# A change to a kernel

A Trainium2 kernel in raw Bass. Each change is traced through the code before it is run; then its result is given, and at the end why.

## The inputs

From the reference program:

~~~python
D_MODEL = 1024
BATCH = 1
SEQ = 256
DEPTH = 1
CHUNK = 64
RET_HEADS = 8
RET_QK_DIM = 64
RET_V_DIM = 128
DSA_HEADS = 8
DSA_HEAD_DIM = 64
DSA_KV_LATENT = 128
IDX_HEADS = 8
IDX_DIM = 64
IDX_TOPK = 256
Q_BLOCK = 128
N_BUCKETS = 32
MAX_DISTANCE = 128
N_GROUPS = 4
EXPERTS_PER_GROUP = 4
N_EXPERTS = N_GROUPS * EXPERTS_PER_GROUP
EXPERT_FF = 256
EXPERT_TOPK = 2
MOE_BLOCK = 4096
ROPE_BASE = 10000.0
NORM_EPS = 1e-6
GN_EPS = 1e-5
IN_SPLITS = (RET_HEADS * RET_QK_DIM, RET_HEADS * RET_QK_DIM, RET_HEADS * RET_V_DIM, RET_HEADS * RET_V_DIM,
             DSA_HEADS * DSA_HEAD_DIM, DSA_KV_LATENT, IDX_HEADS * IDX_DIM, IDX_DIM, IDX_HEADS)
D_IN = sum(IN_SPLITS)
MOBA_HEADS = 8
MOBA_HEAD_DIM = 64
MOBA_WIDTH = MOBA_HEADS * MOBA_HEAD_DIM
MOBA_BLOCK = 256
MOBA_TOPK = 3
MOBA_QCHUNK = 128
HGRN_HEADS = 4
HGRN_KDIM = 128
HGRN_VDIM = 128
HGRN_WIDTH = HGRN_HEADS * HGRN_VDIM
HGRN_CHUNK = 64
LOG_DECAY_MASK = -1e4
EXP_CLIP = 30.0
REL_BUCKETS = 32
REL_MAX_DIST = 2048
def setup_inputs(seed=0):
    out = dict(first_inputs(seed))
    for name, value in second_inputs(seed + 1).items():
        if name != "x":
            out[name + "_2"] = value
    return out
def setup_inputs(seed=0):
    import zlib
    import numpy as np
    out = dict(_drawn_inputs(seed))
    spreads = {}
    factors = {'b_ada': 6.07,
     'norm_mix_g': 3.943,
     'ret_gn_g': 7.783,
     'dsa_kv_norm_g': 8.0,
     'rel_bias': 3.607,
     'b_gate': 8.0,
     'norm_ffn_g': 3.242,
     'b_group_router': 8.0,
     'b_expert_router': 8.0,
     'q_norm_gain_2': 8.0,
     'k_norm_gain_2': 8.0,
     'hgrn_out_gain_2': 4.115,
     'rel_bias_2': 5.686}
    for name, (base, spread) in spreads.items():
        noise = np.random.default_rng([zlib.crc32(name.encode()), seed]).standard_normal(out[name].shape)
        drawn = base * np.exp(spread * noise) if base else spread * noise
        out[name] = jnp.asarray(drawn.astype(out[name].dtype))
    for name, factor in factors.items():
        out[name] = (out[name] * factor).astype(out[name].dtype)
    return out
~~~

## The kernel

This version passes the check below. Parts that the changes do not touch are left out, as marked.

~~~python
import math
from contextlib import ExitStack
import numpy as np
import concourse.bass as bass
from concourse import mybir
F32 = mybir.dt.float32
F32R = mybir.dt.float32r
U8 = mybir.dt.uint8
ALU = mybir.AluOpType
ACT = mybir.ActivationFunctionType
AX = mybir.AxisListType
NRAW = 4
# ... lines 13 to 19 left out
class Queue:
    def __init__(self, eng, sem):
        self.eng, self.sem, self.n, self.seen = eng, sem, 0, {}
    def wait(self, *waits):
        for w in waits:
# ... lines 25 to 29 left out
    def __call__(self, fn, *waits):
        self.wait(*waits)
        fn(self.eng).then_inc(self.sem, 1)
        self.n += 1
        return (self.sem, self.n)
class Land:
    def __init__(self, sem):
        self.sem, self.n = sem, 0
    def __call__(self, q, dst, src, *waits):
        q.wait(*waits)
        q.eng.dma_start(dst, src).then_inc(self.sem, 16)
        self.n += 16
        return (self.sem, self.n)
def program(nc, I, out):
    ctx = ExitStack()
    with ctx:
        def sb(name, shape, dt=F32):
            return ctx.enter_context(nc.sbuf_tensor("s_" + name, shape, dt))
        def sem(name):
            return ctx.enter_context(nc.semaphore("q_" + name))
        def land(name):
            return Land(sem("d_" + name))
        PB = [ctx.enter_context(nc.psum_tensor(f"p_{i}", [128, 512], F32)) for i in range(8)]
        PZ, PT, PM = PB[0:4], PB[4:6], PB[6:8]
# ... lines 54 to 56 left out
        Ah, Al = sb("Ah", [128, 8, 256], F32R), sb("Al", [128, 8, 256], F32R)
        Bh, Bl = sb("Bh", [128, 8, 256], F32R), sb("Bl", [128, 8, 256], F32R)
        Ch, Cl = sb("Ch", [128, 4, 256], F32R), sb("Cl", [128, 4, 256], F32R)
        X = sb("X", [128, 2, 1024])
        ZC01 = sb("ZC", [128, 2048])
        ZC = [ZC01[:, 1024 * j:1024 * j + 1024].rearrange("p (t d) -> p t d", t=2) for j in range(2)]
        GS = sb("GS", [128, 2, 2, 1024])
# ... lines 64 to 69 left out
        YR = sb("YR", [128, 2048])
# ... lines 71 to 79 left out
        mc = sb("mc", [128, 2, 16])
        mcols = sb("mcols", [128, 4, 8])
        ones = sb("ones", [128, 128])
        mhalf = sb("mhalf", [128, 32])
        st = sb("st", [128, 512])
# ... lines 85 to 96 left out
        pe, act, dve = Queue(nc.tensor, sem("pe")), Queue(nc.scalar, sem("act")), Queue(nc.vector, sem("dve"))
        pool, sp = Queue(nc.gpsimd, sem("pool")), Queue(nc.sync, sem("sp"))
# ... lines 99 to 104 left out
        zfree = [[], []]
# ... lines 106 to 113 left out
        lo_pool = [1 << 30]
# ... lines 115 to 125 left out
        def split_more(upto=1 << 30):
            while splitting[0] and count["split"] < min(count["load"], upto):
                i = count["split"]
                if count["hl"] >= count["used"] + NHL:
                    return
                r = raw[:, i % NRAW, :]
                s = count["hl"] % NHL
                count["hl"] += 1
                count["split"] += 1
                a = act(lambda e, s=s, r=r: e.activation(hi[:, s, :], r, ACT.Copy), raw_tok[i], hl_free[s])
                low = pool if i % lo_pool[0] == lo_pool[0] - 1 else dve
                d = low(lambda e, s=s, r=r: e.tensor_tensor(lo[:, s, :], r, hi[:, s, :].bitcast(F32), ALU.subtract), a)
                split_tok[i] = (s, [a, d])
                raw_release(i, d)
# ... lines 140 to 166 left out
        def piece(xh, xl, ks, banks, n, first, last, waits, bank_waits, nk=2):
            while None in [waits[k // 2] for k in ks]:
# ... lines 169 to 172 left out
            ts = []
            for tt in range(2):
# ... lines 175 to 180 left out
                ts.append(pe(run, toks, [waits[k // 2] for k in ks], bank_waits[tt]))
# ... lines 182 to 184 left out
        def chunk(xh, xl, waits, n=512, nk=8, pumps=1):
# ... lines 186 to 188 left out
            for h in range(nk // 2):
                t = piece(xh, xl, range(2 * h, 2 * h + 2), banks, n, h == 0, h == nk // 2 - 1, waits, [zfree[b], zfree[b]])
                pump(pumps)
            return b, banks, t
        def ld_cols(wt, c0, c1, k0, nk=2):
            def parts(r):
                v = r.rearrange("p (k n) -> p k n", k=nk)
                src = wt.rearrange("(k p) n -> p k n", p=128)
                return [(v[:, :, 0:c1 - c0], src[:, k0:k0 + nk, c0:c1])]
# ... lines 198 to 234 left out
        for e in range(17):
            if e < 16:
                loads.extend(w13(e, h) for h in range(4))
            if e:
                loads.extend(one_k(I["w_exp_down"][e - 1], k) for k in range(2))
        loads.extend(one_k(I["w_ple_2"], k) for k in range(2))
# ... lines 241 to 281 left out
        t_mh = pool(lambda e: e.memset(mhalf[:, :], -0.5))
# ... lines 283 to 285 left out
        def load_bias(a, *waits):
            toks = []
            for tt in range(2):
# ... lines 289 to 292 left out
                toks.append(one_land(f"bias{a}{tt}")(pool, dst, src, t_scr, *waits))
# ... lines 294 to 319 left out
        sn_free = [None]
        mod_tok = {}
        cols_of = {0: 0, 1: 0, 2: 1, 3: 1, 6: 2, 7: 2, 8: 3, 9: 3}
        def ada_products(bank, *waits):
            n = ada_n[0]
            ada_n[0] += 1
            for hs in ((0,), (1,)) if n < 4 else ((0, 1),):
                def run(e, hs=hs):
                    for h in hs:
                        w = ada_place(2 * n + h).rearrange("p (k n) -> p k n", k=4)
                        for j in range(4):
                            r = e.matmul(bank[32 * j:32 * j + 32, :], CS[:, 4 * h + j, :], w[:, j, :],
                                         start=h == 0, stop=h == 1, tile_position=(0, 32 * j))
                    return r
                t = pe(run, [ada_tok[2 * n + h] for h in hs], t_cs, *waits)
                for h in hs:
                    ada_done[2 * n + h] = t
                ada_more(8 if n < 4 else 20)
            return n, t
        def ada_sum(n, bank, t, sn, *waits):
            if n < 4:
                tc = dve(lambda e: e.tensor_copy(sn, bank[:, :]), t, *waits)
            else:
                tc = act(lambda e: e.activation(sn, bank[:, :], ACT.Copy), t, *waits)
                mfree[0] = [tc]
                yield
            if n in cols_of:
# ... lines 347 to 350 left out
                tp = pe(run, tc, t_blob, *mfree[1])
                m, c = cols_of[n], 4 * (n % 2)
                t = dve(lambda e: e.tensor_reduce(mcols[:, m, c:c + 4], PM[1][:, :].rearrange("p (j g c) -> p j g c", j=4, g=4)[:, :, :, 0],
                                                  AX.X, ALU.add), tp)
            else:
                G, c = (G1 if n < 6 else G2), 512 * (n % 2)
                tp = pe(lambda e: e.matmul(PM[1][:, :], ones[:, :], sn, start=True, stop=True), tc, t_ones, *mfree[1])
                t = dve(lambda e: e.tensor_tensor(G[:, c:c + 512], PM[1][:, :], G[:, c:c + 512], ALU.add), tp, t_g)
            sn_free[0] = tp
            mfree[1] = [t]
            mod_tok[n] = t
        def ada_steps():
            n, t = ada_products(PM[0], mfree[0])
            yield from ada_sum(n, PM[0], t, SN[:, :], sn_free[0])
# ... lines 365 to 367 left out
        def rstd(dst, ssq, n, count, eps, *waits):
            t = pool(lambda e: e.tensor_scalar(dst, ssq, 1.0 / count, eps, ALU.mult, ALU.add), *waits)
            return pool(lambda e: e.tensor_tensor(dst, dst, mhalf[:, 0:n], ALU.pow), t, t_mh)
        def rms_rows(src, dst, scol, *waits):
            out_t = []
            toks = []
            for tt in range(2):
                toks.append(act(lambda e, tt=tt: e.activation(dst[:, tt, :], src[:, tt, :], ACT.Square,
                                                              accum_out=st[:, scol + tt:scol + tt + 1]), *waits))
            r = rstd(st[:, scol + 2:scol + 4], st[:, scol:scol + 2], 2, 1024.0, 1e-6, toks)
            for tt in range(2):
                out_t.append(dve(lambda e, tt=tt: e.tensor_scalar(dst[:, tt, :], src[:, tt, :],
                                                                  st[:, scol + 2 + tt:scol + 3 + tt], None, ALU.mult), r))
            return out_t
        ti = [0]
        def to_cols(src, K, dh, dl, toks, scale=None, bias=None, full=None, after=(), ks=None):
            got = []
            for k0 in ks or range(0, K, 2):
                b = ti[0] % 2
                ti[0] += 1
                def run(e, k0=k0, b=b):
                    for k in range(2):
                        for tt in range(2):
                            r = e.transpose(PT[b][:, 256 * k + 128 * tt:256 * k + 128 * tt + 128],
                                            src(tt, k0 + k), ident)
                    return r
                t = pe(run, toks, t_blob, *tfree[b])
                p2 = PT[b][:, :].rearrange("p (k t) -> p k t", k=2)
                if scale is None:
                    a = act(lambda e, k0=k0, p2=p2: e.activation(dh[:, k0:k0 + 2, :], p2, ACT.Copy), t, *after)
                    d = dve(lambda e, k0=k0, p2=p2: e.tensor_tensor(dl[:, k0:k0 + 2, :], p2,
                                                                   dh[:, k0:k0 + 2, :].bitcast(F32), ALU.subtract), a)
                    tfree[b] = [a, d]
                    got.append([a, d])
                elif full is None:
                    ds = []
                    for k in range(2):
                        a = act(lambda e, k=k: e.activation(dh[:, k0 + k, :], p2[:, k, :], ACT.Copy,
                                                            scale=scale[:, k0 + k:k0 + k + 1]), t, *after)
                    for k in range(2):
                        d = dve(lambda e, k=k: e.scalar_tensor_tensor(
                            out=dl[:, k0 + k, :], in0=p2[:, k, :], scalar=scale[:, k0 + k:k0 + k + 1],
                            in1=dh[:, k0 + k, :].bitcast(F32), op0=ALU.mult, op1=ALU.subtract), a)
                    tfree[b] = [a, d]
                    got.append([a, d])
                else:
                    ds = []
                    for k in range(2):
                        ds.append(dve(lambda e, k=k, k0=k0, p2=p2: e.tensor_scalar(
                            full[:, k0 + k, :], p2[:, k, :], scale[:, k0 + k:k0 + k + 1], bias[:, k0 + k:k0 + k + 1],
                            ALU.mult, ALU.add), t, *after))
                    tfree[b] = ds
                    a = act(lambda e, k0=k0: e.activation(dh[:, k0:k0 + 2, :], full[:, k0:k0 + 2, :], ACT.Copy), ds, *after)
                    d = dve(lambda e, k0=k0: e.tensor_tensor(dl[:, k0:k0 + 2, :], full[:, k0:k0 + 2, :],
                                                            dh[:, k0:k0 + 2, :].bitcast(F32), ALU.subtract), a)
                    got.append([a, d])
            return got
        def later(got, ks, skip, *args, **kw):
            def steps():
                for _ in range(skip):
                    yield
                for k0 in ks:
                    got[k0 // 2] = to_cols(*args, ks=(k0,), **kw)[0]
                    yield
            bg.insert(0, steps())
        def cols_ahead(*args, **kw):
            got = [*to_cols(*args, ks=(0, 2), **kw), None, None]
            later(got, (4, 6), 0, *args, **kw)
            return got
        def turn(src, dst, toks, after, engine=None, scale=None):
            got = []
            for k0 in range(0, 4, 2):
                b = ti[0] % 2
                ti[0] += 1
                def run(e, k0=k0, b=b):
                    for k in range(2):
                        for tt in range(2):
                            r = e.transpose(PT[b][:, 256 * k + 128 * tt:256 * k + 128 * tt + 128],
                                            src[:, tt, 128 * (k0 + k):128 * (k0 + k) + 128], ident)
# ... lines 447 to 449 left out
                if scale is None:
                    t = act(lambda e, k0=k0, p2=p2: e.activation(dst[:, k0:k0 + 2, :], p2, ACT.Copy), t, *after)
                else:
                    t = dve(lambda e, k0=k0, p2=p2: e.tensor_scalar(dst[:, k0:k0 + 2, :], p2, scale, None, ALU.mult), t, *after)
# ... lines 454 to 456 left out
        def copy_z(banks, dst, t, *after):
            a = act(lambda e: e.activation(dst(0), banks[0][:, :], ACT.Copy), t[0], *after)
            d = dve(lambda e: e.tensor_copy(dst(1), banks[1][:, :]), t[1], *after)
            return [a, d]
        def attend(qT, kT, v, bias, O, t_q, t_k, t_v, t_b, o_after):
            res = tk["attend res"] = []
            l_free, p_free = [], []
            for tt in range(2):
# ... lines 465 to 469 left out
                for g in range(2):
# ... lines 471 to 478 left out
                    for par in range(2):
                        d = dve(lambda e, par=par, g=g, Lv=Lv, bv=bv, ns=ns: e.scalar_tensor_tensor(
                            out=Lv[:, 4 * g + par:4 * g + 4:2, :],
                            in0=PM[par][:, :].rearrange("p (h s) -> p h s", h=2)[:, :, 0:ns], scalar=0.125,
                            in1=bv[:, 4 * g + par:4 * g + 4:2, :], op0=ALU.mult, op1=ALU.add), t, t_b, l_free)
# ... lines 484 to 488 left out
                mx = dve(lambda e, Lv=Lv, tt=tt: e.tensor_reduce(st[:, 32 + 8 * tt:40 + 8 * tt], Lv, AX.X, ALU.max), lt)
                nm = dve(lambda e, tt=tt: e.tensor_scalar(st[:, 48 + 8 * tt:56 + 8 * tt], st[:, 32 + 8 * tt:40 + 8 * tt], -1.0, None, ALU.mult), mx)
                ex = []
                for h in range(8):
                    ex.append(act(lambda e, h=h, Lv=Lv, tt=tt: e.activation(
                        Lv[:, h, :], Lv[:, h, :], ACT.Exp, bias=st[:, 48 + 8 * tt + h:49 + 8 * tt + h],
                        accum_out=st[:, 64 + 8 * tt + h:65 + 8 * tt + h]), nm))
                rc = dve(lambda e, tt=tt: e.reciprocal(st[:, 80 + 8 * tt:88 + 8 * tt], st[:, 64 + 8 * tt:72 + 8 * tt]), ex)
# ... lines 497 to 530 left out
                p_free = [t]
                rb = st[:, 80 + 8 * tt:88 + 8 * tt].unsqueeze(2).broadcast_to([128, 8, 64])
                d = dve(lambda e, tt=tt, rb=rb: e.tensor_tensor(
                    O[:, tt, :].rearrange("p (h d) -> p h d", h=8), PM[0][:, :].rearrange("p (h d) -> p h d", h=8), rb, ALU.mult),
                    t, rc, *o_after)
                mfree[0] = [d]
                res.append(d)
                yield
        XR = YR[:, :].rearrange("p (t d) -> p t d", t=2)
        sns = [L[:, 512 * n:512 * n + 512] for n in range(4)]
        tp = [ada_products(PZ[0])]
        t_x = one_land("x")(sp, X[:, :, :], I["x"][0].rearrange("(t p) d -> p t d", p=128))
        tp.append(ada_products(PZ[1]))
        list(ada_sum(tp[0][0], PZ[0], tp[0][1], sns[0]))
        tp.append(ada_products(PZ[2]))
# ... lines 546 to 555 stand in the diff
        mb = VC[:, 47:79].rearrange("p (m c) -> p m c", m=4)
        t_mb = dve(lambda e: e.tensor_tensor(mcols[:, 0:2, :], mcols[:, 0:2, :], mb[:, 0:2, :], ALU.add), mod_tok[0], mod_tok[1], mod_tok[2], mod_tok[3], t_vc)
# ... lines 558 to 567 stand in the diff
            split_more()
            i, s, toks = take()
            wh, wl = wview(s, 4)
            def run(e, h=h, wh=wh, wl=wl):
                for tt in range(2):
                    for j in range(4):
                        k = 4 * h + j
                        r = mm3(e, banks[tt][:, 0:256], Ah[:, k, tt * 128:tt * 128 + 128], Al[:, k, tt * 128:tt * 128 + 128],
                                wh[:, j, :], wl[:, j, :], h == 0 and j == 0, h == 1 and j == 3)
                return r
            t = pe(run, toks, t_u[2 * h:2 * h + 2], zfree[0])
            used(s, t)
        ada_more(20)
        ak = []
        for tt in range(2):
            ak.append(act(lambda e, tt=tt: e.activation(KV[:, tt, :], banks[tt][:, 0:128], ACT.Square, accum_out=st[:, 4 + tt:5 + tt]), t))
        t_r = rstd(st[:, 6:8], st[:, 4:6], 2, 128.0, 1e-6, ak)
        t_kv, t_ik, t_iw = [], [], []
        for tt in range(2):
# ... lines 587 to 589 left out
            t_kv.append(dve(lambda e, tt=tt: e.tensor_scalar(KV[:, tt, :], banks[tt][:, 0:128], st[:, 6 + tt:7 + tt], None, ALU.mult), t, t_r, ak))
        zfree[0] = [*ak, *t_ik, *t_iw, *t_kv]
# ... lines 592 to 600 left out
        def dsa():
# ... lines 602 to 632 left out
            for tt in (1, 0):
                ns = 128 * (tt + 1)
                for g in range(2):
# ... lines 636 to 643 left out
                    for par in range(2):
                        rv = L[:, 512 * par:512 * par + 512].rearrange("p (h s) -> p h s", h=2)[:, :, 0:ns]
                        a = act(lambda e, par=par, rv=rv, ns=ns: e.activation(
                            rv, PM[par][:, :].rearrange("p (h s) -> p h s", h=2)[:, :, 0:ns], ACT.Relu), t, r_free[par], t_u)
                        mfree[par] = [a]
                        for j in range(2):
# ... lines 650 to 654 left out
                            else:
                                d = dve(lambda e, rv=rv, w=w, j=j, tt=tt, ns=ns: e.scalar_tensor_tensor(
                                    out=sc[:, tt, 0:ns], in0=rv[:, j, :], scalar=w, in1=sc[:, tt, 0:ns],
                                    op0=ALU.mult, op1=ALU.add), a, sc_t[tt])
# ... lines 659 to 668 left out
            for tt in (1, 0):
                ns = 128 * (tt + 1)
                d = dve(lambda e, tt=tt, ns=ns: e.scalar_tensor_tensor(
                    out=W[:, 1, tt, 0:ns], in0=sc[:, tt, 0:ns], scalar=64 ** -0.5 * 8 ** -0.5, in1=adm[:, tt, 0:ns],
                    op0=ALU.mult, op1=ALU.add), sc_t[tt])
                for r in range(8):
                    a, bb = W[:, (r + 1) % 2, tt, 0:ns], W[:, r % 2, tt, 0:ns]
                    d = dve(lambda e, a=a: e.max(st[:, 96:104], a), d)
                    d = dve(lambda e, a=a, bb=bb: e.match_replace(bb, st[:, 96:104], a, TAKEN), d)
# ... lines 678 to 681 left out
                sel_t.append(pool(lambda e, bv=bv, tt=tt, ns=ns: e.tensor_tensor(
                    bv, bv, sc[:, tt, 0:ns].unsqueeze(1).broadcast_to([128, 8, ns]), ALU.add), d, t_bias))
# ... lines 684 to 691 left out
            tk["dsa t_C"] = to_cols(lambda tt, k: DO[:, tt, 128 * k:128 * k + 128], 4, Ch, Cl, t_o)
            yield
        def retention():
# ... lines 695 to 708 left out
            for h2 in range(4):
# ... lines 710 to 735 left out
                for tt in range(2):
                    for j in range(2):
# ... lines 738 to 740 left out
                        s1 = dve(lambda e, c=c, q=q: e.bn_stats(st[:, q:q + 6], PT[0][:, c:c + 128]), t)
                        s2 = dve(lambda e, h=h, tt=tt, q=q: e.bn_aggr(st[:, 256 + 16 * tt + 2 * h:258 + 16 * tt + 2 * h], st[:, q:q + 6]), s1)
# ... lines 743 to 748 left out
            mv = st[:, 256:288].rearrange("p (t h a) -> p t h a", t=2, a=2)
            rs = st[:, 288:304].rearrange("p (t h) -> p t h", t=2)
            t = pool(lambda e: e.tensor_scalar(rs, mv[:, :, :, 1], 1e-5, None, ALU.add), res)
            t = pool(lambda e: e.tensor_tensor(rs, rs, mhalf[:, 0:16].rearrange("p (t h) -> p t h", t=2), ALU.pow), t, t_mh)
# ... lines 753 to 765 left out
            for k0 in range(0, 8, 2):
                t_B.extend(to_cols(lambda tt, k: YO[:, tt, 128 * k:128 * k + 128], 8, Bh, Bl, t_y, g_ret, ks=(k0,)))
# ... lines 768 to 773 left out
        for j, name in enumerate(first_block):
            b, banks, t = chunk(Ah, Al, t_u)
            lo_pool[0] = 2
            if name in ("iq", "dq"):
                z = ZC[0] if name == "iq" else ZC[1]
                ready[name] = copy_z(banks, lambda tt: z[:, tt, :], t)
                zfree[b] = ready[name]
            elif name in ("rq", "rk"):
# ... lines 782 to 791 left out
                for tt in range(2):
# ... lines 793 to 798 left out
                    for a in range(2):
                        ss = rope_s[:, tt, 32 * a:32 * a + 32].unsqueeze(1).broadcast_to([128, 8, 32])
                        ds.append(dve(lambda e, p=p, tmp=tmp, ss=ss, a=a: e.tensor_tensor(tmp[:, :, a, :], p[:, :, 1 - a, :], ss, ALU.mult),
                                      t, t_u, free_zc.get(tt)))
                    d = pool(lambda e, zz=zz, tmp=tmp: e.tensor_tensor(zz, zz, tmp, ALU.add), d0, ds)
                    free_zc[tt] = d
                    got.append(d)
                    zfree[b] = [*zfree[b], d0, *ds] if tt else [d0, *ds]
                ready[name] = got
            elif name in ("rv0", "rv1"):
                c = 512 * (name == "rv1")
                ready[name] = copy_z(banks, lambda tt: RV[:, tt, c:c + 512], t, t_u)
                zfree[b] = ready[name]
            else:
# ... lines 813 to 817 left out
                zfree[b] = fr
            if ada_n[0] < 10:
                ada_chunk()
        def gate(w, n, b, banks, t, bias):
            fr = []
            for tt in range(2):
                z = GS[:, w, tt, 512 * n:512 * n + 512]
                if bias:
                    d = dve(lambda e, tt=tt, z=z: e.tensor_tensor(z, banks[tt][:, :], z, ALU.add), t, t_gs)
                    a = act(lambda e, z=z: e.activation(z, z, ACT.Sigmoid), d)
                else:
                    d = a = act(lambda e, tt=tt, z=z: e.activation(z, banks[tt][:, :], ACT.Sigmoid), t, t_Bm, tk["hgrn qk"])
                fr.append(d)
                t_gate[(w, tt, n)] = a
            zfree[b] = fr
        def branch(w, n, b, banks, t):
            fr = []
            for tt in range(2):
# ... lines 836 to 838 left out
                if w == 0:
                    m = GS[:, 1, tt, 512 * n:512 * n + 512]
                    d = (pool if tt else dve)(lambda e, z=z, m=m: e.tensor_tensor(m, m, z, ALU.add), d, m_tok[(tt, n)])
                m_tok[(tt, n)] = d
            zfree[b] = fr
        t_gs = [one_land(f"gs{tt}{w}")(pool, GS[:, w, tt, :], I["b_gate"][:, 1024 * w:1024 * w + 1024].broadcast_to([128, 1024]),
                                       ada_done[18], ada_done[19]) for w in range(2) for tt in range(2)]
        t_gate, m_tok = {}, {}
        M = GS[:, 1, :, :]
        for w in range(2):
            for n in range(2):
                gate(w, n, *chunk(Ah, Al, t_u), True)
        while "dsa t_C" not in tk:
            pump()
        for n in range(2):
            branch(1, n, *chunk(Ch, Cl, tk["dsa t_C"], nk=4))
        finish()
        ada_after[20], ada_after[21], ada_after[22], ada_after[23] = t_y, (pe.sem, pe.n), tk["retention res"], tk["retention res"]
        ada_more(24)
# ... lines 858 to 864 stand in the diff
        def add_to_x(n, toks):
            return [(pool if tt else dve)(lambda e, tt=tt: e.tensor_tensor(
                X[:, tt, 512 * n:512 * n + 512], X[:, tt, 512 * n:512 * n + 512], ZC[n][:, tt, :], ALU.add), toks[tt]) for tt in range(2)]
        def squares(src, junk, n, c, *waits):
            return [act(lambda e, tt=tt: e.activation(junk[:, tt, 512 * n:512 * n + 512], src[:, tt, 512 * n:512 * n + 512], ACT.Square,
                                                      accum_out=st[:, c + 2 * n + tt:c + 2 * n + tt + 1]), *waits) for tt in range(2)]
        X2 = PP[:, :].rearrange("p (t d) -> p t d", t=2)
        t_h, t_sq = [], []
        for n in range(2):
            b, banks, t = chunk(Ah, Al, t_Bm)
            zfree[b] = gained(G1, n, banks, t, mod_tok[4], mod_tok[5], tk["retention turned"], t_xr)
            got = add_to_x(n, zfree[b])
            t_h += got
            if n:
                list(ada_steps())
            t_sq += squares(X, X2, n, 480, got, tk["retention res"])
        list(ada_steps())
        t = pool(lambda e: e.tensor_tensor(st[:, 8:10], st[:, 480:482], st[:, 482:484], ALU.add), t_sq)
        r = rstd(st[:, 10:12], st[:, 8:10], 2, 1024.0, 1e-6, t)
        t_x2 = [dve(lambda e, tt=tt: e.tensor_scalar(X2[:, tt, :], X[:, tt, :], st[:, 10 + tt:11 + tt], None, ALU.mult), r) for tt in range(2)]
        t_mb = dve(lambda e: e.tensor_tensor(mcols[:, 2:4, :], mcols[:, 2:4, :], mb[:, 2:4, :], ALU.add), mod_tok[6], mod_tok[7], mod_tok[8], mod_tok[9])
        t_m2 = dve(lambda e: e.scalar_tensor_tensor(out=mc[:, 0, 8:16], in0=mcols[:, 3, :], scalar=1.0, in1=g_ffn,
                                                    op0=ALU.add, op1=ALU.mult), t_mb, t_vc)
        uF2 = YR[:, :].rearrange("p (k t) -> p k t", k=8)
        t_u2 = cols_ahead(lambda tt, k: X2[:, tt, 128 * k:128 * k + 128], 8, Bh, Bl, t_x2, mc[:, 0, 8:16], mcols[:, 2, :], uF2,
                       after=[t_m2, t_mb, (pe.sem, pe.n)])
        def router():
# ... lines 892 to 897 left out
            t_rl = dve(lambda e: e.tensor_tensor(rl[:, :, :], PM[0][:, 0:64].rearrange("p (t n) -> p t n", t=2)[:, :, 0:20],
                                                 RB[:, :].unsqueeze(1).broadcast_to([128, 2, 20]), ALU.add), t, t_rb)
            mfree[0] = [t_rl]
            def v2(c, n):
                return st[:, c:c + 2 * n].rearrange("p (t n) -> p t n", t=2)
            def bc(a, n):
                return a.broadcast_to([128, 2, n])
            def first_max(val, n, rev, c, *waits):
                m, k, km, o = v2(c, 1), v2(c + 2, n), v2(c + 2 + 2 * n, 1), v2(c + 4 + 2 * n, n)
                d0 = dve(lambda e: e.tensor_reduce(m, val, AX.X, ALU.max), *waits)
                d = dve(lambda e: e.tensor_tensor(k, val, bc(m, n), ALU.is_equal), d0)
                d = dve(lambda e: e.tensor_tensor(k, k, rev.unsqueeze(1).broadcast_to([128, 2, n]), ALU.mult), d)
                d = dve(lambda e: e.tensor_reduce(km, k, AX.X, ALU.max), d)
# ... lines 911 to 917 left out
            dgs = dve(lambda e: e.tensor_reduce(gs, ge, AX.X, ALU.add), a1)
            big = v2(340, 4)
            d = dve(lambda e: e.tensor_scalar(big, go, 1e30, -1e30, ALU.mult, ALU.add), d)
            em = v2(348, 16)
            d = dve(lambda e: e.tensor_tensor(em.rearrange("p t (g j) -> p t g j", g=4), el.rearrange("p t (g j) -> p t g j", g=4),
                                              big.unsqueeze(3).broadcast_to([128, 2, 4, 4]), ALU.add), d)
            m1, o1, d = first_max(em, 16, rev16, 380, d)
            em2 = v2(448, 16)
            d = dve(lambda e: e.scalar_tensor_tensor(out=em2, in0=o1, scalar=TAKEN, in1=em, op0=ALU.mult, op1=ALU.add), d)
# ... lines 927 to 931 left out
            d = dve(lambda e: e.tensor_reduce(m2, em2, AX.X, ALU.max), t_em2, tk["retention res"])
            d = dve(lambda e: e.tensor_tensor(k2, em2, bc(m2, 16), ALU.is_equal), d)
            d = dve(lambda e: e.tensor_tensor(k2, k2, rev16.unsqueeze(1).broadcast_to([128, 2, 16]), ALU.mult), d)
            d = dve(lambda e: e.tensor_reduce(km2, k2, AX.X, ALU.max), d)
# ... lines 936 to 939 left out
            d = dve(lambda e: e.scalar_tensor_tensor(out=dn, in0=ev, scalar=1.0, in1=gs, op0=ALU.add, op1=ALU.mult), a, dgs)
            d = dve(lambda e: e.reciprocal(wv, dn), d)
            d = dve(lambda e: e.tensor_tensor(o2, o2, bc(ev, 16), ALU.mult), d)
            d = dve(lambda e: e.tensor_tensor(o2, o2, o1, ALU.add), d)
            t_gates = dve(lambda e: e.tensor_tensor(gates[:, :, :], o2, bc(wv, 16), ALU.mult), d)
            return t_gates
        yz = [*zfree[0], *zfree[1]]
        hid_free, c_free = [tk["dsa t_C"], tk["dsa t_C"]], [[], []]
# ... lines 948 to 950 left out
        def up(e_, ts_before):
            got = None
            banks = PM if e_ else PZ[0:2]
            for h in range(4):
                if e_ and h == 1:
                    got = turn_hid((e_ - 1) % 2, ts_before)
                t = piece(Bh, Bl, range(2 * h, 2 * h + 2), banks, 512, h == 0, h == 3, t_u2, mfree if e_ else [zfree[0], zfree[0]])
                pump()
                if e_ == 0 and h == 2:
                    t_gates.append(router())
            hb = e_ % 2
            ts = []
            for tt in range(2):
                a = act(lambda e, tt=tt: e.activation(sg[:, tt, :], banks[tt][:, 0:256], ACT.Silu), t[tt], sg_free[tt])
                d = dve(lambda e, tt=tt: e.scalar_tensor_tensor(
                    out=hid[:, hb, tt, :], in0=banks[tt][:, 256:512], scalar=gates[:, tt, e_:e_ + 1], in1=sg[:, tt, :],
                    op0=ALU.mult, op1=ALU.mult), a, t[tt], t_gates, hid_free[hb])
                sg_free[tt] = d
                if e_:
                    mfree[tt] = [a, d]
                else:
                    yz.extend([a, d])
                ts.append(d)
            return ts, got
        def turn_hid(hb, ts):
            ch, cl = Ch[:, 2 * hb:2 * hb + 2, :], Cl[:, 2 * hb:2 * hb + 2, :]
# ... lines 977 to 983 stand in the diff
                def run(e, k=k, s=s):
                    for tt in range(2):
                        for n in range(2):
                            r = mm3(e, PZ[2 * tt + n][:, :], xh[:, k, 128 * tt:128 * tt + 128], xl[:, k, 128 * tt:128 * tt + 128],
                                    hi[:, s, 512 * n:512 * n + 512], lo[:, s, 512 * n:512 * n + 512], first and k == 0, last and k == 1)
# ... lines 989 to 999 stand in the diff
        t_p = one_land("p")(sp, pr, I["p_2"][0, 0].rearrange("(t p) d -> p t d", p=128), t_h, ada_done[21])
        t_mf = one_land("masks")(sp, G1[:, :], I["masks"], t_h)
# ... lines 1002 to 1015 stand in the diff
        t_gy = [gained(G2, n, [PZ[n], PZ[2 + n]], t, mod_tok[10], mod_tok[11]) for n in range(2)]
        zfree[0] = zfree[1] = [*t_gy[0], *t_gy[1]]
        for n in range(2):
            got = add_to_x(n, t_gy[n])
            t_h += got
            hg = []
            for tt in range(2):
                c = slice(512 * n, 512 * n + 512)
                hg.append((pool if tt else dve)(lambda e, tt=tt, c=c: e.tensor_tensor(
                    X3[:, tt, c], X[:, tt, c], BI[:, 1024:2048][:, c], ALU.mult), got, t_fg, t_u2))
                t_hg[tt].append(hg[tt])
            t_sq += [dve(lambda e, tt=tt, c=c: e.scalar_tensor_tensor(
                out=X4[:, tt, c], in0=X[:, tt, c], scalar=1.0, in1=X[:, tt, c], op0=ALU.mult, op1=ALU.mult,
# ... lines 1029 to 1047 stand in the diff
        t_xf = [act(lambda e, tt=tt: e.activation(X[:, tt, :], X3[:, tt, :], ACT.Copy, scale=st[:, 500 + tt:501 + tt]), r1, t_hg[tt], t_sq, t_h)
                for tt in range(2)]
        def hgrn():
            fA, S = L[:, 0:1024].rearrange("p (h t) -> p h t", h=4), L[:, 1024:2048].rearrange("p (h t) -> p h t", h=4)
            qks = [(PP[:, 0:1024].rearrange("p (h t) -> p h t", h=4), PP[:, 1024:2048].rearrange("p (h t) -> p h t", h=4)),
                   tuple(GS[:, 0, j, :].rearrange("p (h t) -> p h t", h=4) for j in range(2))]
            SC = BI[:, 0:1536].rearrange("p (a h t) -> p a h t", a=3, h=4)
            while "bf" not in ready:
                yield
            tq, tkey, tf = [], [], []
            for nm, z, q in (("bq", ZC[0], tq), ("bf", ZC[1], tkey)):
                for k0 in range(0, 4, 2):
                    b = ti[0] % 2
                    ti[0] += 1
                    def run(e, k0=k0, b=b, z=z):
                        for k in range(2):
                            for tt in range(2):
                                r = e.transpose(PT[b][:, 256 * k + 128 * tt:256 * k + 128 * tt + 128],
                                                z[:, tt, 128 * (k0 + k):128 * (k0 + k) + 128], ident)
# ... lines 1067 to 1069 left out
                    if nm == "bq":
                        a = act(lambda e, k0=k0, p2=p2: e.activation(T1[:, k0:k0 + 2, :], p2, ACT.Silu), t, t_gates)
                        tq.append(a)
                        tfree[b] = [a]
                    else:
                        a = act(lambda e, k0=k0, p2=p2: e.activation(T2[:, k0:k0 + 2, :], p2, ACT.Sigmoid, scale=-1.0), t)
                        a2 = act(lambda e, k0=k0, p2=p2: e.activation(fA[:, k0:k0 + 2, :], p2, ACT.Sigmoid), t, t_x4)
# ... lines 1077 to 1084 left out
            def scaled(lv):
                qs, ks = qks[lv % 2]
                d = dve(lambda e: e.tensor_tensor(qs, T1[:, :, :], fA, ALU.mult), tq, t_A, qk_free[lv % 2], t_x4, t_u3)
                g = pool(lambda e: e.tensor_tensor(ks, T2[:, :, :], S, ALU.mult), tkey, t_Sl, qk_free[lv % 2], t_x4, t_u3)
                return qs, ks, [d, g]
# ... lines 1090 to 1136 left out
            for tt in range(2):
# ... lines 1138 to 1150 left out
                d = dve(lambda e, tt=tt, sq=sq: e.tensor_reduce(st[:, 20 + 4 * tt:24 + 4 * tt], sq.rearrange("p (h d) -> p h d", h=4), AX.X, ALU.add), a)
                r = rstd(st[:, 104 + 4 * tt:108 + 4 * tt], st[:, 20 + 4 * tt:24 + 4 * tt], 4, 128.0, 1e-6, d)
                yield
                d = dve(lambda e, tt=tt, yb=yb: e.tensor_tensor(
                    yb.rearrange("p (h d) -> p h d", h=4), PM[tt][:, :].rearrange("p (h d) -> p h d", h=4),
                    st[:, 104 + 4 * tt:108 + 4 * tt].unsqueeze(2).broadcast_to([128, 4, 128]), ALU.mult), r, t, t_u3)
# ... lines 1157 to 1164 left out
            t_yb.extend(to_cols(lambda tt, k: YB[:, tt, 128 * k:128 * k + 128], 4, Bh[:, 4:8, :], Bl[:, 4:8, :], t, g_hg, after=[t_u3]))
            yield
        def moba():
# ... lines 1168 to 1185 left out
            t_ya.extend(to_cols(lambda tt, k: sgw[:, tt, 128 * k:128 * k + 128], 4, Bh[:, 0:4, :], Bl[:, 0:4, :], t, after=[t_u3]))
# ... lines 1187 to 1193 left out
        lo_pool[0] = 1 << 30
        zcl = [None, None]
        def normed(name, z, got, t_z):
            yield
            c = {"aq": 112, "ak": 32}[name] + 200
            ready[name] = [dve(lambda e, tt=tt: e.tensor_tensor(
                z[:, tt, :].rearrange("p (h d) -> p h d", h=8), z[:, tt, :].rearrange("p (h d) -> p h d", h=8),
                st[:, c + 8 * tt:c + 8 * tt + 8].unsqueeze(2).broadcast_to([128, 8, 64]), ALU.mult), *got[tt], t_z) for tt in range(2)]
        t_silu, t_yb, t_ya = {}, [], []
        names = ["bq", "bf", "bi", "aq", "ak", "bg", "av", "ag", "ga0", "ga1", "gb0", "gb1"]
        for name in names:
            b, banks, t = chunk(Ah, Al, t_u3)
            if name in ("bq", "bf", "bi", "av"):
                z = {"bq": ZC[0], "bf": ZC[1], "bi": BV, "av": AV}[name]
                ready[name] = copy_z(banks, lambda tt: z[:, tt, :], t, t_h, t_x4, t_masks)
                zfree[b] = ready[name]
            elif name in ("bg", "ag"):
# ... lines 1211 to 1213 left out
                zfree[b] = t_silu[name]
            elif name in ("aq", "ak"):
# ... lines 1216 to 1218 left out
                zfree[b] = t_z = copy_z(banks, lambda tt: z[:, tt, :], t, tk["hgrn turned"])
                got = []
                for tt in range(2):
# ... lines 1222 to 1224 left out
                    d = dve(lambda e, sq=sq, c0=c0: e.tensor_reduce(st[:, c0:c0 + 8], sq.rearrange("p (h d) -> p h d", h=8), AX.X, ALU.add), a)
                    zcl[tt] = d
                    r = rstd(st[:, c0 + 200:c0 + 208], st[:, c0:c0 + 8], 8, 64.0, 1e-6, d)
                    got.append((r, a))
                bg.insert(0, normed(name, z, got, t_z))
            else:
                while "hgrn qk" not in tk:
                    pump()
                gate(0 if name[1] == "a" else 1, int(name[2]), b, banks, t, False)
        while len(t_yb) < 2:
            pump()
        for n in range(2):
            branch(1, n, *chunk(Bh[:, 4:8, :], Bl[:, 4:8, :], t_yb, nk=4))
        finish()
# ... lines 1239 to 1245 stand in the diff
        for n in range(2):
            b, banks, t = chunk(Ah, Al, t_Bm)
# ... lines 1248 to 1254 stand in the diff
        for n in range(2):
            b, banks, t = chunk(Bh, Bl, t_hT)
            fr = []
            for tt in range(2):
                z = ZC[n][:, tt, :]
                xs = X[:, tt, 512 * n:512 * n + 512]
                a = act(lambda e, tt=tt, z=z: e.activation(z, banks[tt][:, :], ACT.Sigmoid), t, zc_free[n])
                fr.append(a)
                d = dve(lambda e, tt=tt, z=z, n=n: e.tensor_tensor(z, z, PL[tt][n], ALU.mult), a, t_pl[(tt, n)])
                d = dve(lambda e, z=z, xs=xs: e.tensor_tensor(xs, xs, z, ALU.add), d, t_hT)
                t_out.append(o_land[2 * n + tt](sp, ov[:, tt, 512 * n:512 * n + 512], xs, d))
            zfree[b] = fr
        sp.wait(t_out)
def constants():
    p = np.arange(128)
# ... lines 1270 to 1331 left out
~~~

## The check

Each version is built for the chip and then run in the instruction-level simulator with its race detector on. The run must end, and the outputs must be finite and agree with the reference within bounds. A version can fail by a data race, a semaphore race, a deadlock, NaN or inf, wrong values, a read of memory that it has not written, or a refusal by the build. The simulator fills memory that was never written with NaN and refuses most reads of bytes that still belong to an earlier tile.

## Change 1, to the kernel above

~~~diff
--- before.py
+++ after.py
@@ -546,10 +546,10 @@
         list(ada_sum(tp[1][0], PZ[1], tp[1][1], sns[1]))
         t_xr = rms_rows(X, XR, 0, t_x)
         list(ada_sum(tp[2][0], PZ[2], tp[2][1], sns[2]))
-        tp.append(ada_products(PZ[3]))
         t = pe(lambda e: e.transpose(PT[1][:, 0:71], VR[0:71, :], ident[0:71, 0:71]), t_vr)
         t_vc = dve(lambda e: e.tensor_copy(VC[:, 8:79], PT[1][:, 0:71]), t)
         tfree[1] = [t_vc]
+        tp.append(ada_products(PZ[3]))
         list(ada_sum(tp[3][0], PZ[3], tp[3][1], sns[3]))
         zfree[0] = zfree[1] = [mod_tok[3]]
         load_more()
@@ -558,10 +558,12 @@
         t_m = dve(lambda e: e.scalar_tensor_tensor(out=mc[:, 0, 0:8], in0=mcols[:, 1, :], scalar=1.0, in1=g_mix,
                                                    op0=ALU.add, op1=ALU.mult), t_mb, t_vc)
         splitting[0] = True
-        split_more(2)
         uF = L[:, :].rearrange("p (k t) -> p k t", k=8)
-        t_u = to_cols(lambda tt, k: XR[:, tt, 128 * k:128 * k + 128], 8, Ah, Al, t_xr, mc[:, 0, 0:8], mcols[:, 0, :], uF,
-                      after=[t_m, t_mb, sn_free[0]])
+        t_u = []
+        for k0 in range(0, 8, 2):
+            t_u += to_cols(lambda tt, k: XR[:, tt, 128 * k:128 * k + 128], 8, Ah, Al, t_xr, mc[:, 0, 0:8], mcols[:, 0, :], uF,
+                           after=[t_m, t_mb, sn_free[0]], ks=(k0,))
+            split_more(k0 // 2)
         banks = PZ[0:2]
         zi[0] = 1
         for h in range(2):
@@ -858,7 +860,7 @@
         t_Bm = [None] * 4
         for n in range(2):
             branch(0, n, *chunk(Bh, Bl, t_B))
-            later(t_Bm, (4 * n, 4 * n + 2), 1, lambda tt, k: M[:, tt, 128 * k:128 * k + 128], 8, Ah, Al, [m_tok[(0, n)], m_tok[(1, n)]])
+            later(t_Bm, (4 * n, 4 * n + 2), 1 - n, lambda tt, k: M[:, tt, 128 * k:128 * k + 128], 8, Ah, Al, [m_tok[(0, n)], m_tok[(1, n)]])
         def gained(gain, n, banks, t, *waits):
             return [dve(lambda e, tt=tt: e.tensor_tensor(ZC[n][:, tt, :], gain[:, 512 * n:512 * n + 512], banks[tt][:, :], ALU.mult), t, *waits)
                     for tt in range(2)]
@@ -977,7 +979,7 @@
             got = to_cols(lambda tt, k: hid[:, hb, tt, 128 * k:128 * k + 128], 2, ch, cl, ts, after=c_free[hb])
             hid_free[hb] = got
             return got
-        def rows_piece(xh, xl, waits, bank_waits, first, last):
+        def rows_piece(xh, xl, waits, bank_waits, first, last, between=None):
             for k in range(2):
                 split_more()
                 i, s, toks = take()
@@ -989,11 +991,13 @@
                     return r
                 t = pe(run, toks, waits, *bank_waits)
                 used(s, t)
+                if between and k == 0:
+                    between()
             return t
-        def down(e_, got):
+        def down(e_, got, between=None):
             hb = e_ % 2
             ch, cl = Ch[:, 2 * hb:2 * hb + 2, :], Cl[:, 2 * hb:2 * hb + 2, :]
-            t = rows_piece(ch, cl, got, yz if e_ == 0 else [], e_ == 0, e_ == 15)
+            t = rows_piece(ch, cl, got, yz if e_ == 0 else [], e_ == 0, e_ == 15, between)
             c_free[hb] = [t]
             return t
         pr = L[:, 0:512].rearrange("p (t d) -> p t d", t=2)
@@ -1002,14 +1006,15 @@
         t_fg = one_land("fg")(sp, BI[:, 1024:2048], I["norm_final_g"].rearrange("(a n) -> a n", a=1).broadcast_to([128, 1024]), ada_done[23])
         ts = up(0, None)[0]
         t_masks = dve(lambda e: e.tensor_copy(masks[:, :, :], G1[:, :].rearrange("p (l t) -> p l t", l=8)), t_mf)
-        for e_ in range(16):
-            if e_ < 15:
-                ts, got = up(e_ + 1, ts)
-            else:
-                t_pT = to_cols(lambda tt, k: pr[:, tt, 128 * k:128 * k + 128], 2, Ch, Cl, t_p, after=c_free[0])
-                got = turn_hid(1, ts)
-                lo_pool[0] = 1 << 30
-            t = down(e_, got)
+        last = []
+        def turn_last():
+            last.extend(turn_hid(1, ts))
+            lo_pool[0] = 1 << 30
+        for e_ in range(15):
+            ts, got = up(e_ + 1, ts)
+            down(e_, got, turn_last if e_ == 14 else None)
+        t_pT = to_cols(lambda tt, k: pr[:, tt, 128 * k:128 * k + 128], 2, Ch, Cl, t_p, after=c_free[0])
+        t = down(15, last)
         X3 = PP[:, :].rearrange("p (t d) -> p t d", t=2)
         X4 = YR[:, :].rearrange("p (t d) -> p t d", t=2)
         t_h, t_sq, t_hg = [], [], [[], []]
@@ -1029,19 +1034,19 @@
                 accum_out=st[:, 488 + 2 * n + tt:489 + 2 * n + tt]), got, t_gates) for tt in range(2)]
             t_sq += squares(X3, L[:, :].rearrange("p (t d) -> p t d", t=2), n, 492, hg, t_pT)
         PL = [[G2[:, 0:512], G2[:, 512:1024]], [SN[:, :], sg[:, :, :].rearrange("p a b -> p (a b)")]]
-        t = rows_piece(Ch, Cl, [t_pT], [*zfree[0], *zfree[1]], True, True)
+        t = rows_piece(Ch, Cl, t_pT, [*zfree[0], *zfree[1]], True, True)
         t_pl = {}
         for tt in range(2):
             for n in range(2):
                 t_pl[(tt, n)] = act(lambda e, tt=tt, n=n: e.activation(PL[tt][n], PZ[2 * tt + n][:, :], ACT.Copy), t, t_h, sg_free)
         zfree[0] = zfree[1] = list(t_pl.values())
         v = st[:, 488:496].rearrange("p (s n t) -> p s n t", s=2, n=2)
-        t = pool(lambda e: e.tensor_tensor(st[:, 496:500].rearrange("p (s t) -> p s t", s=2), v[:, :, 0, :], v[:, :, 1, :], ALU.add), t_sq)
-        r1 = rstd(st[:, 500:502], st[:, 496:498], 2, 1024.0, 1e-6, t)
-        t = pool(lambda e: e.tensor_tensor(st[:, 498:500], st[:, 498:500], st[:, 500:502], ALU.mult), r1)
-        t = pool(lambda e: e.tensor_tensor(st[:, 498:500], st[:, 498:500], st[:, 500:502], ALU.mult), t)
-        t = rstd(st[:, 504:506], st[:, 498:500], 2, 1024.0, 1e-6, t)
-        r2 = pool(lambda e: e.tensor_tensor(st[:, 506:508], st[:, 504:506], st[:, 500:502], ALU.mult), t)
+        ts = pool(lambda e: e.tensor_tensor(st[:, 496:500].rearrange("p (s t) -> p s t", s=2), v[:, :, 0, :], v[:, :, 1, :], ALU.add), t_sq)
+        t = pool(lambda e: e.tensor_scalar(st[:, 502:504], st[:, 496:498], 1e-6 / 1024.0, 1e-12, ALU.mult, ALU.add), ts)
+        t2 = pool(lambda e: e.tensor_scalar(st[:, 504:506], st[:, 498:500], 1.0 / 1024.0, None, ALU.mult), ts)
+        t = pool(lambda e: e.tensor_tensor(st[:, 504:506], st[:, 504:506], st[:, 502:504], ALU.add), t, t2)
+        r2 = pool(lambda e: e.tensor_tensor(st[:, 506:508], st[:, 504:506], mhalf[:, 0:2], ALU.pow), t, t_mh)
+        r1 = rstd(st[:, 500:502], st[:, 496:498], 2, 1024.0, 1e-6, ts)
         t_x4 = [dve(lambda e, tt=tt: e.tensor_scalar(X4[:, tt, :], X3[:, tt, :], st[:, 506 + tt:507 + tt], None, ALU.mult), r2, t_hg[tt])
                 for tt in range(2)]
         t_u3 = cols_ahead(lambda tt, k: X4[:, tt, 128 * k:128 * k + 128], 8, Ah, Al, t_x4, g_in2, after=[(pe.sem, pe.n), t_vc])
@@ -1239,7 +1244,7 @@
         t_Bm = [None] * 4
         for n in range(2):
             branch(0, n, *chunk(Bh[:, 0:4, :], Bl[:, 0:4, :], t_ya, nk=4))
-            later(t_Bm, (4 * n, 4 * n + 2), 1, lambda tt, k: M[:, tt, 128 * k:128 * k + 128], 8, Ah, Al, [m_tok[(0, n)], m_tok[(1, n)]],
+            later(t_Bm, (4 * n, 4 * n + 2), 1 - n, lambda tt, k: M[:, tt, 128 * k:128 * k + 128], 8, Ah, Al, [m_tok[(0, n)], m_tok[(1, n)]],
                   after=[(pe.sem, pe.n)])
         zc_free = [tk["moba turned"], tk["moba turned"]]
         t_h, t_hT = [], [None] * 4
@@ -1248,7 +1253,7 @@
             got = [dve(lambda e, tt=tt: e.tensor_tensor(X[:, tt, 512 * n:512 * n + 512], X[:, tt, 512 * n:512 * n + 512], banks[tt][:, :], ALU.add), t, t_xf)
                    for tt in range(2)]
             zfree[b] = got
-            later(t_hT, (4 * n, 4 * n + 2), 1, lambda tt, k: X[:, tt, 128 * k:128 * k + 128], 8, Bh, Bl, got)
+            later(t_hT, (4 * n, 4 * n + 2), 1 - n, lambda tt, k: X[:, tt, 128 * k:128 * k + 128], 8, Bh, Bl, got)
         o_land = [land(f"out{n}") for n in range(4)]
         t_out = []
         ov = out[0].rearrange("(t p) d -> p t d", p=128)
~~~

### Trace

1. The hunks, in order.
- H1: `ada_products(PZ[3])` moves behind the transpose into `PT[1]` and the copy `t_vc` into `VC`. It touches the pe queue and `PZ[3]`.
- H2: `split_more(2)` goes. `to_cols` is called once per `k0`, followed by `split_more(k0 // 2)`. It touches `PT`, `uF` (in `L`), `Ah/Al`, `hi/lo`.
- H3: the skip of `later(t_Bm, ...)` becomes `1 - n`. It touches `Ah/Al`, `PT`, `M`.
- H4, H5: `rows_piece` and `down` gain a `between` callback, run after k = 0.
- H6: `turn_hid(1, ts)` for expert 15 moves inside `down(14)`, `t_pT` follows it, then `down(15, last)`. It touches `Ch/Cl`, `hid`, `PT`, `PZ`, `lo_pool`.
- H7: `[t_pT]` becomes `t_pT`, and `r1`, `r2` get a new pool chain on `st[:, 496:508]`.
- H8, H9: the skip becomes `1 - n` for the second `t_Bm` and for `t_hT` (`Bh/Bl`).

2. H1. The list `tp` still receives entry 3 before `ada_sum(tp[3][0], PZ[3], ...)` reads it. The matmuls write `PZ[3]` = `PB[3]` and the transpose writes `PT[1]` = `PB[5]`, so the banks differ. Both keep their waits: `t_vr`, and `ada_tok`, `t_cs`. A cycle would need `t_vr` to depend on the fourth products. The definition of `t_vr` is left out, but it exists before both positions in program order, so every token it waits on was issued earlier.

3. H2. `ks or range(0, K, 2)` with `ks=(0,)` sees a non-empty tuple, so each call makes one trip and returns one `[a, d]`. After k0 = 0, 2, 4, 6, `t_u` has four entries in the old order, and `t_u[2 * h:2 * h + 2]` and `waits[k // 2]` index as before. `ti` alternates the `PT` bank as before, since the printed `split_more` never touches it.

The limits `upto` are 0, 1, 2, 3, so up to three splits are interleaved against the old two. Is a third slot overwritten early? `if count["hl"] >= count["used"] + NHL: return` caps the count, and the copy waits on `raw_tok[i], hl_free[s]`. Each wait names a token already issued, which rules out a cycle.

4. H3. With skip 0 at n = 1, the first pump runs `to_cols` for k0 = 4 one step sooner. It reads `M` after `m_tok[(0, 1)], m_tok[(1, 1)]`, evaluated after `branch`. It overwrites `Ah[:, 4:6]` with no `after`. Who read `Ah` last? The gate chunks `chunk(Ah, Al, t_u)`. The act write waits on `t`, a later count of the pe semaphore. The Trainium skill page "PSUM — Partial Sum Buffer" states that matmuls start and complete in program order, and an increment attached to the instruction fires on completion. That count therefore covers the earlier readers.

Can the matmuls consume `Ah[:, 4:8]` before it is written? `piece` has `while None in [waits[k // 2] for k in ks]:`, whose body is left out, and passes `waits[k // 2]` to pe. The n = 0 generator keeps skip 1.

5. H8. The same shape, with `after=[(pe.sem, pe.n)]` evaluated when `later` is called. No matmul that reads the old `Ah` is issued after that call.

H9: for n = 1, `to_cols` overwrites `Bh[:, 4:8]` after `got`, the dve adds into `X[:, :, 512:1024]`. The last readers of `Bh[:, 4:8]` are the `branch(1, ...)` matmuls, far earlier on pe and covered by the transpose token `t`.

6. H4 to H6, old order for the tail: `up(15)` (which turns hid 0, expert 14, into `Ch[:, 0:2]`), `down(14)`, `t_pT`, `turn_hid(1)`, `down(15)`.

New order: `up(15)`, `down(14)` k = 0, `turn_hid(1, ts)`, `down(14)` k = 1, `t_pT`, `down(15)`.
- `ts` in `turn_last` is a variable of `program`, read at call time. At e_ = 14 it holds the result of `up(15, ...)`, the dve writes of `hid[:, 1]`, since 15 % 2 = 1.
- The destination `Ch[:, 2:4]` was last read by `down(13)`, and `after=c_free[1]` is that token. `down(14)` reads `Ch[:, 0:2]` only.
- The transposes write `PT[b]` = `PB[4]` or `PB[5]` after `tfree[b]`, while the open accumulation sits in `PZ[0:4]`. The same page says `first_mm` clears bits only in the bank it writes, so the group is untouched.
- `t_pT` writes `Ch[:, 0:2]` with `after=c_free[0]`, set on return from `down(14)` to its k = 1 token. It does not overlap `Ch[:, 2:4]`, which `down(15)` reads after `last`.
- `last` is filled before use, and `last=True` is still passed at e_ = 15.
- `lo_pool` changes a little earlier. This only selects dve over pool for `lo`, and the token `d` is recorded either way.

7. H7, first line. `pe(run, toks, waits, *bank_waits)` receives `t_pT` = `[[a, d]]`. The body of `Queue.wait` is left out. `down` hands `got` from `to_cols`, the same nesting, to the same parameter, and `[t_pT]` was one level deeper, so the unwrapped form names the same two tokens.

8. H7, arithmetic. Let A = `st[496:498]` (sum of X²), B = `st[498:500]` (sum of X3²), r1 = (A/1024 + ε)^-0.5, ε = 1e-6.
- Old: r2 = r1·(B·r1²/1024 + ε)^-0.5 = (B/1024 + ε/r1²)^-0.5 = (B/1024 + εA/1024 + ε²)^-0.5.
- New: `st[502:504]` = A·1e-6/1024 + 1e-12, `st[504:506]` = B/1024, their sum raised to -0.5 into `st[506:508]`.

The two agree exactly, and the sum is at least 1e-12, so the power is finite.

9. H7, ordering and memory.
- `st[502:504]` is the new address. It is written by the first `tensor_scalar` after `ts` and read by the add that waits on `t, t2`.
- Other printed users of `st` near it: the router's `v2(448, 16)` covers 448:480, `first_max(em, 16, rev16, 380, d)` ends at 380 + 36 + 32 = 448, and the squares use 480:484 and 488:496. None reaches 502. Some router lines are left out; `ts` waits on `t_sq`, whose dve members wait on `t_gates`, the end of the router.
- The pow waits on the add and on `t_mh`; `mhalf[:, 0:2]` matches the width.
- `r1` writes 500:502 after `ts`, disjoint from 502:504, and no new instruction reads it. `t_xf` waits on `r1`; `t_x4` waits on `r2`.
- A is read by two pool instructions and written by none after `ts`; the in-place writes to 498:500 are gone.
- `tensor_scalar(..., c, None, ALU.mult)` on pool has SBUF operands only, and the retention line `pool(... tensor_scalar(rs, ..., 1e-5, None, ALU.add))` shows the single-operation form building on that engine.

10. Weighing. No printed line gives a certain fault. The riskiest new access is the write of `Ch[:, 2:4]` between the two halves of `down(14)`, closed by `after=c_free[hb]` in `turn_hid`. Next is the earlier overwrite of `Ah[:, 4:8]`, closed by the pe token `t` in `to_cols`. The remaining doubt lies in the unprinted pump and slot bookkeeping. The version is expected to pass.

Verdict before the run: it passes the check (chance of passing: 87 in 100).

### Result

The version passed the check.

## Why change 1 passed

A near version failed with a data race:

~~~text
RaceCondition: Single-core race (core 0)
WRITE(s_Ch) without proper synchronization with prior op READ(s_Ch) which is PE instruction #2436, but this WRITE is only synchronized with PE instructions through #2431.
Prior Instruction I-5313 :  PE Matmult out=[dt.float32@p_1_set:[[512, 128], [1, 512]]] in=[dt.float32r@s_lo_set+3584:[[4096, 128], [1, 512]], dt.float32r@s_Ch_set+256:[[1024, 128], [1, 128]]] start_tensor_calc=False stop_tensor_calc=False tile_size=(128, 128) tile_position=(0, 0) 
[cut]
~~~

From that version to this one:

~~~diff
--- before.py
+++ after.py
@@ -1010,10 +1010,9 @@
         def turn_last():
             last.extend(turn_hid(1, ts))
-            t_pT.extend(to_cols(lambda tt, k: pr[:, tt, 128 * k:128 * k + 128], 2, Ch, Cl, t_p, after=[(pe.sem, pe.n)]))
             lo_pool[0] = 1 << 30
-        t_pT = []
         for e_ in range(15):
             ts, got = up(e_ + 1, ts)
             down(e_, got, turn_last if e_ == 14 else None)
+        t_pT = to_cols(lambda tt, k: pr[:, tt, 128 * k:128 * k + 128], 2, Ch, Cl, t_p, after=c_free[0])
         t = down(15, last)
         X3 = PP[:, :].rearrange("p (t d) -> p t d", t=2)
~~~

The tightest place is the reuse of `Ch[:, 0:2]`. `down(14)` has `hb` = 0 and reads it in two pe pieces, k = 0 and k = 1, and the new `between()` runs between them. `t_pT` overwrites that region with `to_cols(..., 2, Ch, Cl, t_p, after=c_free[0])`.

In the passing version this call follows the loop, and `c_free[hb] = [t]` has by then stored the k = 1 token, so the write waits for the last reader. `turn_hid(1, ts)` may sit inside `between` because it writes `Ch[:, 2:4]`, last read by `down(13)` and covered by `after=c_free[hb]`.

The near version issued `t_pT` inside `turn_last` with `after=[(pe.sem, pe.n)]`. That count covers only pe work issued so far, not the k = 1 piece. The message shows this: the write of `s_Ch` is synchronized through PE #2431, and the read is #2436. The reader I-5313 takes `s_Ch_set+256`, which is `Ch[:, 1, 0:128]` (k = 1, tt = 0), into `p_1`, which is `PZ[1]` (tt = 0, n = 1). The writer is cut from the message and is likely the activation into `dh[:, 0:2, :]`.

The rule comes from the message: an overwrite by another engine must be synchronized through the last reader. The Trainium skill page "Trainium Architecture — The Big Picture" states that engines synchronize only through semaphores.

The trace in hindsight. The forecast was right. Step 6 decided it: `t_pT` waits on `after=c_free[0]`, "set on return from `down(14)` to its k = 1 token". Step 10 ranked the write of `Ch[:, 2:4]` as riskiest and left out the `t_pT` write of `Ch[:, 0:2]`, where the near version raced. Steps 2, 3, 4, 7 and 9 rested in part on left-out lines: `t_vr`, the slot bookkeeping, the pump loop in `piece`, `Queue.wait`, and router lines. The pass settles those doubts for the simulator only; a chip was not run.

To carry over. When work is moved into a callback that runs between the pieces of one accumulation, check that each buffer it overwrites is not read by a piece still to be issued. A wait on the current pe count covers only matmuls already issued.
